# A change to a kernel

A Trainium2 kernel in raw Bass for eight cores. Each change is traced through the code before it is run; then its result is given, and at the end why.

## The inputs

From the reference program:

~~~python
D_MODEL = 1024
BATCH = 1
SEQ = 512
DEPTH = 2
CHUNK = 64
N_A_LAYERS = DEPTH // 2
N_B_LAYERS = DEPTH - N_A_LAYERS
D_FF = 2816
D_RNN = D_MODEL
LRU_BLOCKS = 4
LRU_BLOCK_W = D_RNN // LRU_BLOCKS
CONV_WIDTH = 4
LRU_C = 8.0
N_HEADS = 16
N_KV_HEADS = 2
HEAD_DIM = 64
Q_PER_KV = N_HEADS // N_KV_HEADS
WINDOW = 128
WINDOW_CHUNKS = WINDOW // CHUNK
BAND = WINDOW_CHUNKS * CHUNK
ROPE_THETA = 500000.0
ROPE_DIM = HEAD_DIM // 4
EPS = 1e-6
MASK_VALUE = -1e30
kernel_name = "yoco_rglru_swa_sink_macaron"
_drawn_inputs = setup_inputs
def setup_inputs(seed: int = 0) -> dict:
    key = jax.random.key(seed)
    ks = jax.random.split(key, 20)
    f32 = jnp.float32
    def nrm(k, shape, fan_in):
        return jax.random.normal(k, shape, f32) * (fan_in ** -0.5)
    def gain(k, shape):
        return 1.0 + 0.01 * jax.random.normal(k, shape, f32)
    a0 = jax.random.uniform(ks[10], (N_A_LAYERS, D_RNN), f32, 0.9, 0.999)
    return {
        "x": jax.random.normal(ks[0], (BATCH, SEQ, D_MODEL), f32),
        "ffn_norm": gain(ks[1], (DEPTH, 2, D_MODEL)),
        "ffn_w_gu": nrm(ks[2], (DEPTH, 2, D_MODEL, 2 * D_FF), D_MODEL),
        "ffn_w_down": nrm(ks[3], (DEPTH, 2, D_FF, D_MODEL), D_FF),
        "mix_norm": gain(ks[4], (DEPTH, D_MODEL)),
        "lru_w_in": nrm(ks[5], (N_A_LAYERS, D_MODEL, 2 * D_RNN), D_MODEL),
        "lru_conv_w": nrm(ks[6], (N_A_LAYERS, CONV_WIDTH, D_RNN), CONV_WIDTH),
        "lru_conv_b": 0.01 * jax.random.normal(ks[7], (N_A_LAYERS, D_RNN), f32),
        "lru_gate_w": nrm(ks[8], (N_A_LAYERS, 2, LRU_BLOCKS, LRU_BLOCK_W, LRU_BLOCK_W), LRU_BLOCK_W),
        "lru_gate_b": 0.01 * jax.random.normal(ks[9], (N_A_LAYERS, 2, D_RNN), f32),
        "lru_a_param": jnp.log(a0) - jnp.log1p(-a0),
        "lru_w_out": nrm(ks[11], (N_A_LAYERS, D_RNN, D_MODEL), D_RNN),
        "kv_norm": gain(ks[12], (D_MODEL,)),
        "w_kv": nrm(ks[13], (D_MODEL, 2 * N_KV_HEADS * HEAD_DIM), D_MODEL),
        "attn_w_q": nrm(ks[14], (N_B_LAYERS, D_MODEL, N_HEADS * HEAD_DIM), D_MODEL),
        "attn_sinks": 0.5 * jax.random.normal(ks[15], (N_B_LAYERS, N_HEADS), f32),
        "attn_w_o": nrm(ks[16], (N_B_LAYERS, N_HEADS * HEAD_DIM, D_MODEL), N_HEADS * HEAD_DIM),
        "final_norm": gain(ks[17], (D_MODEL,)),
    }
def setup_inputs(seed=0):
    import zlib
    import numpy as np
    out = dict(_drawn_inputs(seed))
    spreads = {}
    factors = {'ffn_norm': 6.748,
     'mix_norm': 8.0,
     'lru_conv_b': 3.726,
     'lru_gate_b': 8.0,
     'kv_norm': 31.914,
     'attn_sinks': 8.0,
     'final_norm': 32.96}
    for name, (base, spread) in spreads.items():
        noise = np.random.default_rng([zlib.crc32(name.encode()), seed]).standard_normal(out[name].shape)
        drawn = base * np.exp(spread * noise) if base else spread * noise
        out[name] = __import__('jax').numpy.asarray(drawn.astype(out[name].dtype))
    for name, factor in factors.items():
        out[name] = (out[name] * factor).astype(out[name].dtype)
    return out
~~~

## The kernel

This version passes the check below. Parts that the changes do not touch are left out, as marked.

~~~python
from contextlib import ExitStack
import numpy as np
import concourse.bass as bass
from concourse import mybir
F32 = mybir.dt.float32
F32R = mybir.dt.float32r
ALU = mybir.AluOpType
ACT = mybir.ActivationFunctionType
AX_X = mybir.AxisListType.X
CORES = 8
CHUNK_OF_CORE = (0, 7, 2, 5, 1, 6, 3, 4)
P = 128
S = 512
D = 1024
DT = D // P
F = 2816
FT = F // P
CHUNK = 64
BAND = 2 * CHUNK
OWN = S - CHUNK
# ... lines 21 to 28 left out
BLK = DT * P
HALF = BLK // 2
# ... lines 31 to 33 left out
PARTS = ((0, 6), (6, 8), (14, 8))
assert sum(n for _, n in PARTS) == FT
V_FFN, V_MIX, V_KV, V_FINAL, V_CONVW, V_CONVB, V_GATEB, V_A = 0, 32, 48, 56, 64, 96, 104, 120
V_SINK = 128
V_END = V_SINK + 8
T_ID, T_FOLD, T_KCOS, T_KSIN, T_QCOS, T_QSIN = 0, 128, 192, 208, 224, 240
T_RESET, T_MASK, T_END = 256, 264, 264 + 2 * BAND
# ... lines 41 to 49 stand in the diff
GU_BLOCKS = sum(CHUNK_BLOCKS)
FFN_BLOCKS = GU_BLOCKS + FT
KV_BLOCKS = 2
FFN = [OUT + DT, OUT + DT + FFN_BLOCKS]
# ... lines 54 to 59 left out
PROJ = [(OUT, DT, BAND, 1.0), (FFN[0] + GU_BLOCKS, FT, BAND, 0.5), (KV + KV_BLOCKS, FT, CHUNK, 0.5),
# ... lines 61 to 65 left out
GAINS = [(V_FFN + 8, BAND), (V_FFN + 16, CHUNK), (V_MIX + 8, CHUNK), (V_FFN + 24, CHUNK), (V_FINAL, CHUNK)]
SUMS = [2, 6, 10, 14, 16]
M_GATE, M_FFN, M_KV, M_Q = 0, (1, 2, 5), 3, 4
KV_STREAM = FFN[1] + 10
# ... lines 70 to 84 stand in the diff
def raw_places():
    windows = {(name, n): window for name, list_of in RAW_PLACES.items() for n, window in enumerate(list_of)}
    freed = {place: before for place, (before, _) in windows.items()}
    places = []
    for b in range(N_BLOCKS):
        free = [place for place, (before, until) in windows.items() if (before < 0 or before < b - LEAD) and b < until]
# ... lines 91 to 95 left out
LOADS = [sum(PLACE[n] == PLACE[b] for n in range(b + 1)) for b in range(N_BLOCKS)]
def chunk_ends(f):
    return {FFN[f] + sum(CHUNK_BLOCKS[:c + 1]) - 1: c for c in range(N_CHUNKS)}
def block_columns(b):
    for (_, n), at in zip(PARTS, DOWN1):
        if at <= b < at + DT:
            return n * P
    return BLK
def pieces(b):
    return [slice(0, HALF), slice(HALF, BLK)] if b == N_BLOCKS - 1 else [slice(0, block_columns(b))]
def rest_on_pool(b):
    return RING <= b < XB[2]
POOL_RESTS = {b: sum(rest_on_pool(n) for n in SPLITS if n < b) for b in SPLITS}
DVE_RESTS = {b: sum(not rest_on_pool(n) for n in SPLITS if n < b) for b in SPLITS}
# ... lines 110 to 113 left out
    half = ROPE // 2
    inv = np.power(np.float32(THETA), -np.arange(0, ROPE, 2, dtype=np.float32) / np.float32(ROPE)).astype(np.float32)
    for first, at in ((chunk - 1, T_KCOS), (chunk, T_QCOS)):
# ... lines 117 to 127 left out
def trunk_program(nc, x, params, weights, tables, out):
    with ExitStack() as ctx:
        def sb(name, shape, dt=F32, where=ctx):
            return where.enter_context(nc.sbuf_tensor(name, shape, dt))
        def sem(name):
            return ctx.enter_context(nc.semaphore(name))
        h = sb("h", [P, DT, S])
        raw_early = sb("raw_early", [P, RAW_EARLY, BLK])
        h_band = sb("h_band", [P, DT, BAND])
        rstd = sb("rstd", [P, S])
        sqsum = sb("sqsum", [P, S])
        sq = sb("sq", [P, 2, S])
        tmp = sb("tmp", [P, 4, S])
        tab = sb("tab", [P, T_END])
        vec = sb("vec", [P, V_END])
# ... lines 143 to 150 left out
        rs = sb("rs", [P, 8])
        with ExitStack() as part:
# ... lines 153 to 158 left out
            lru_x = sb("lru_x", [P, 4, S], where=part)
            band_g = sb("band_g", [P, DT, BAND], where=part)
            th = sb("th", [P, 2, S], where=part)
            lru_r = sb("lru_r", [P, 4, S], where=part)
            lru_i = sb("lru_i", [P, 4, S], where=part)
# ... lines 164 to 171 left out
        with ExitStack() as part:
# ... lines 173 to 175 left out
            silu_t = sb("silu_t", [P, 2, S], where=part)
            gu = sb("gu", [P, 2, 2, S], where=part)
            sqs = sb("sqs", [P, 2, BAND], where=part)
# ... lines 179 to 189 left out
        prob = gu[:, 1, :, :].rearrange("p a (u t) -> p a u t", t=BAND)
        prob_turned = silu_t[:, :, :].rearrange("p a (u t) -> p a u t", t=BAND)
        q_turned = po[:, 0:DT * CHUNK].rearrange("p (k t) -> p k t", t=CHUNK)
        gained = tmp[:, :, :].rearrange("p (n a) s -> p n (a s)", n=2).rearrange("p n (k t) -> p n k t", t=BAND)
        def raw(b):
# ... lines 195 to 199 left out
            if name == "last":
                return raw_last[:, :]
            if name.startswith("slot"):
# ... lines 203 to 209 stand in the diff
        hgv_hi, hgv_lo, actv_hi, actv_lo = (prefix(t) for t in (hg_hi, hg_lo, act_hi, act_lo))
        band_products = products[:, :].rearrange("p (k s) -> p k s", s=BAND)
        own_products = products[:, 0:FT * CHUNK].rearrange("p (k s) -> p k s", s=CHUNK)
# ... lines 213 to 219 stand in the diff
        asq = [tmp[:, 2 + t % 2, :] for t in range(DT)]
        k_turned = sqsum[:, :].rearrange("p (v a t) -> p v a t", v=KV_HEADS, a=2)
        raw_loaded = {place: sem("raw_loaded_" + place[0] + str(place[1])) for place in sorted(set(PLACE))}
# ... lines 223 to 231 left out
        w_used = sem("w_used")
# ... lines 233 to 240 left out
        hg_split = sem("hg_split")
# ... lines 242 to 244 left out
        band_copied = sem("band_copied")
        band_gained = sem("band_gained")
# ... lines 247 to 250 left out
        gate_drained = sem("gate_drained")
        lru_decay = sem("lru_decay")
        lru_starts = sem("lru_starts")
        lru_gated = sem("lru_gated")
        lru_m2 = sem("lru_m2")
# ... lines 256 to 261 stand in the diff
        proj_copied_a = sem("proj_copied_a")
        proj_copied_b = sem("proj_copied_b")
        proj_turned = sem("proj_turned")
# ... lines 265 to 271 left out
        rs_ready = sem("rs_ready")
# ... lines 273 to 304 left out
        def wait_taken(engine, b):
            if b in SPLITS:
                wait_rest(engine, b)
            else:
                engine.wait_ge(w_used, b + 1)
        def wait_left(engine, n):
            last = max(b for b in range(N_BLOCKS) if PLACE[b] == ("first", n))
            wait_taken(engine, last)
        def weight_rest(engine, unit, b, done):
            hi, lo = weight_slot(b)
            cols = slice(0, block_columns(b))
            engine.wait_ge(w_rounded, SPLITS.index(b) + 1)
# ... lines 317 to 324 left out
        def columns(tokens):
            return slice(S - tokens, S)
        @block.sync
        def _(sp):
            def load(b):
# ... lines 330 to 332 left out
                elif place == "act":
                    sp.wait_ge(w_used, LRU0)
                elif place == "prefix":
                    sp.wait_ge(hg_split, 2 * DT)
                    sp.wait_ge(band_copied, 1)
                elif place == "hg":
                    sp.wait_ge(w_used, XB[DT - 1] + 1)
                elif place.startswith("slot"):
                    sp.wait_ge(w_used, LAST_IN_SLOT[int(place[-1])] + 1)
                elif place == "last":
                    sp.wait_ge(y_product, len(Y_PIECES))
# ... lines 344 to 355 left out
        def _(pool):
# ... lines 357 to 359 left out
            def inverse_root(n):
                pool.wait_ge(ms_ready, n + 1)
                nc.gpsimd.tensor_tensor(rs[:, n:n + 1], mean_sq[:, n:n + 1], minus_half[:, :],
                                        ALU.pow).then_inc(rs_ready, 1)
# ... lines 364 to 373 left out
        def _(act):
            def round_weights(b):
                for n in split_behind(b):
                    if b >= 0:
                        act.wait_ge(w_used, b + 1)
                    cols = slice(0, block_columns(n))
                    act.wait_ge(raw_loaded[PLACE[n]], 16 * LOADS[n])
                    nc.scalar.activation(weight_slot(n)[0][:, cols], raw(n)[:, cols], ACT.Copy).then_inc(w_rounded, 1)
            def gain_head(gain, o):
                nc.scalar.activation(hgv_hi[:, o, :], h[:, o, :], ACT.Copy,
                                     scale=vec[:, gain + o:gain + o + 1]).then_inc(hg_rounded, 1)
            def square(norm, o):
                act.wait_ge(sq_summed, 9 * norm + o)
                nc.scalar.activation(sq[:, o % 2, :], h[:, o, :], ACT.Square).then_inc(squared, 1)
            def root(norm):
                act.wait_ge(rms_summed, norm + 1)
                nc.scalar.activation(rstd[:, :], bank[7][:, :], ACT.Sqrt, bias=eps[:, 0:1],
                                     scale=1.0 / D).then_inc(rooted, 1)
            act.dma_start(vec[:, :], params).then_inc(params_loaded, 16)
# ... lines 393 to 396 left out
            act.dma_start(tab[:, :], tables).then_inc(tables_loaded, 16)
            act.wait_ge(params_loaded, 16)
            for o in range(DT):
                act.wait_ge(x_loaded[o], 16)
                gain_head(V_FFN, o)
                if o == 0:
                    round_weights(-RING)
            round_weights(1 - RING)
            for o in range(DT):
                square(0, o)
                if o in (3, 7):
                    round_weights(2 + o // 4 - RING)
            act.wait_ge(consts_set, 2)
            root(0)
            for part, (first, tiles) in enumerate(PARTS):
                for t in range(tiles):
                    b = GU1[part] + 2 * t
                    n = first + t
                    act.wait_ge(drained, b + 1)
                    nc.scalar.activation(tmp[:, 1, :], tmp[:, 0, :], ACT.Silu).then_inc(silu_done, 1)
                    round_weights(b)
# ... lines 418 to 424 stand in the diff
                    b = DOWN1[part] + o
                    if part == len(PARTS) - 1:
                        act.wait_ge(drained, b + 1)
                        square(1, o)
                        gain_head(V_MIX, o)
                    round_weights(b)
            def first_tap(t):
                if t in (0, 2):
                    wait_left(act, t // 2)
                if t >= 4:
                    act.wait_ge(w_used, GATE[(t - 4) // 2] + 1)
                    act.wait_ge(lru_gated, t - 3)
                act.wait_ge(drained, LRU0 + t + 1)
                nc.scalar.activation(lru_x[:, t % 4, :], xpad[:, t % 2, 0:S], ACT.Identity,
                                     bias=vec[:, V_CONVB + t:V_CONVB + t + 1],
                                     scale=vec[:, V_CONVW + t:V_CONVW + t + 1]).then_inc(conv_first, 1)
            def gate(hb, n):
                g, t = n // 2, 2 * hb + n % 2
# ... lines 443 to 449 stand in the diff
                    act.wait_ge(gate_done, 3 * hb + n + 1)
                else:
                    act.wait_ge(w_used, GATE[hb] + 1)
                nc.scalar.activation((lru_i if g else lru_r)[:, t % 4, :], gate_bank(hb, n)[:, :], ACT.Tanh,
                                     bias=half_gate_b[:, 8 * g + t:8 * g + t + 1],
                                     scale=0.5).then_inc(gate_drained, 1)
            def decay(t):
                if t == 0:
                    wait_left(act, 3)
                if t >= 2:
                    act.wait_ge(lru_m2, t - 1)
# ... lines 461 to 466 stand in the diff
                decay(2 * hb)
                decay(2 * hb + 1)
            def roots_m2(hb):
                for t in (2 * hb, 2 * hb + 1):
                    act.wait_ge(lru_m2, t + 1)
                    nc.scalar.activation(m2[t], m2[t], ACT.Sqrt, scale=0.25).then_inc(lru_root, 1)
            nc.scalar.activation(warm[:, :], ones[:, 0:1], ACT.Sqrt)
            root(1)
            act.wait_ge(lru_const, LRU_CONST_STEPS)
            round_weights(XB[0])
# ... lines 477 to 489 stand in the diff
            gate(0, 2)
            gate(0, 3)
            roots_m2(0)
            first_tap(4)
            round_weights(XB[4])
            first_tap(5)
            round_weights(XB[5])
            gate(1, 0)
            gate(1, 1)
# ... lines 499 to 506 stand in the diff
            decays(2)
# ... lines 508 to 513 stand in the diff
            gate(3, 2)
            gate(3, 3)
            roots_m2(3)
            def projection_step(p, i):
                first, blocks, tokens, scale = PROJ[p]
                if i == A_END[p]:
                    act.wait_ge(w_used, first + i + 1)
                    nc.scalar.activation(po[:, 0:HALF], bank[4][:, :], ACT.Copy).then_inc(proj_copied_a, 1)
# ... lines 522 to 525 left out
            def squares(p, half):
                tokens = PROJ[p][2]
                tiles = slice(4 * half, 4 * half + 4)
                act.wait_ge(h_added, 2 * p + half + 1)
                nc.scalar.activation(stream_sq[:, tiles, 0:tokens], h_band[:, tiles, BAND - tokens:BAND],
                                     ACT.Square).then_inc(own_squared, 1)
            def ffn(f):
                p = (1, 2, 4)[f]
                ends = chunk_ends(f)
                def drain_gates(b):
                    c = ends[b]
                    cols = CHUNKS[c][1]
                    act.wait_ge(w_used, b + 1)
                    act.wait_ge(rs_ready, M_FFN[f] + 1)
                    column = rs[:, M_FFN[f]:M_FFN[f] + 1]
                    nc.scalar.activation(silu_t[:, c % 2, 0:cols], bank[2 * (c % 2)][:, 0:cols], ACT.Silu,
                                         scale=column).then_inc(g_drained, 1)
# ... lines 543 to 574 left out
            def attention():
# ... lines 576 to 599 left out
                act.wait_ge(w_used, Q + 4)
                nc.scalar.activation(q_tok[:, 0:HALF], bank[0][:, :], ACT.Copy).then_inc(q_drained, 1)
# ... lines 602 to 622 left out
            nc.scalar.activation(last_rstd[:, 0, :], bank[0][:, 0:CHUNK], ACT.Sqrt, bias=eps[:, 0:1],
                                 scale=1.0 / D).then_inc(rooted, 1)
# ... lines 625 to 628 left out
        def _(dve):
            def split_weights(b):
                for n in split_behind(b):
                    if not rest_on_pool(n):
                        weight_rest(dve, nc.vector, n, w_rest_dve)
            def add_square(norm, o):
                dve.wait_ge(squared, DT * norm + o + 1)
                dve.wait_ge(sq_summed, 9 * norm + o + 1)
                nc.vector.tensor_tensor(sqsum[:, :], sqsum[:, :], sq[:, o % 2, :], ALU.add).then_inc(sq_summed, 1)
            def gain_rest(norm, gain, o):
                dve.wait_ge(hg_rounded, DT * norm + o + 1)
                nc.vector.scalar_tensor_tensor(hgv_lo[:, o, :], h[:, o, :], vec[:, gain + o:gain + o + 1],
                                               hgv_hi[:, o, :].bitcast(F32), ALU.mult,
                                               ALU.subtract).then_inc(hg_split, 1)
# ... lines 643 to 646 left out
            def drain_scaled(dst, b, g):
                dve.wait_ge(w_used, b + 1)
# ... lines 649 to 654 left out
            def lru_constants():
# ... lines 656 to 674 left out
                lc_op(nc.vector.tensor_scalar(nsink[:, :], vec[:, V_SINK:V_SINK + 8], -1.0, None, ALU.mult))
                lc_op(nc.vector.tensor_scalar(half_gate_b[:, :], vec[:, V_GATEB:V_GATEB + 2 * DT], 0.5, None, ALU.mult))
# ... lines 677 to 679 left out
            for o in range(DT):
                gain_rest(0, V_FFN, o)
                if o == 0:
                    split_weights(-RING)
            split_weights(1 - RING)
            for o in range(DT):
                add_square(0, o)
                if o in (3, 7):
                    split_weights(2 + o // 4 - RING)
            invert(0)
            for part, (first, tiles) in enumerate(PARTS):
                for t in range(tiles):
                    b, n = GU1[part] + 2 * t, first + t
                    drain_scaled(tmp[:, 0, :], b, b)
                    split_weights(b)
                    drain_scaled(tmp[:, 2, :], b + 1, b + 1)
                    dve.wait_ge(silu_done, n + 1)
                    dve.wait_ge(drained, b + 2)
                    nc.vector.tensor_tensor(tmp[:, 3, :], tmp[:, 1, :], tmp[:, 2, :], ALU.mult).then_inc(act_product, 1)
                    split_weights(b + 1)
# ... lines 700 to 706 stand in the diff
                    nc.vector.memset(sqsum[:, :], 0.0).then_inc(sq_summed, 1)
                for o in range(DT):
                    b = DOWN1[part] + o
                    dve.wait_ge(w_used, b + 1)
                    nc.vector.scalar_tensor_tensor(h[:, o, :], bank[b % BANKS][:, :], 0.5, h[:, o, :], ALU.mult,
                                                   ALU.add).then_inc(drained, 1)
                    if last and o:
                        add_square(1, o - 1)
                        gain_rest(1, V_MIX, o - 1)
                    if not last:
                        split_weights(b)
            dve.wait_ge(drained, LRU0)
# ... lines 719 to 735 stand in the diff
                    dve.wait_ge(conv_done, t - 1)
                nc.vector.tensor_tensor(xpad[:, t % 2, CONV - 1:CONV - 1 + S], bank[2 + t % 2][:, :], rstd[:, :],
                                        ALU.mult).then_inc(drained, 1)
            def conv(t):
                dve.wait_ge(conv_first, t + 1)
                x_out = lru_x[:, t % 4, :]
                for k in range(1, CONV):
                    if k > 1:
                        dve.wait_ge(conv_step, (CONV - 2) * t + k - 1)
# ... lines 745 to 766 stand in the diff
                    dve.wait_ge(lru_root, t + 1)
                    dve.wait_ge(lru_gated, t + 1)
                    nc.vector.tensor_tensor(u, m2[t], u, ALU.mult).then_inc(lru_u, 1)
                    dve.wait_ge(lru_u, t + 1)
# ... lines 771 to 785 stand in the diff
            drain_conv_input(0)
            split_weights(XB[0])
            conv(0)
            drain_conv_input(1)
# ... lines 790 to 824 stand in the diff
                tiles = slice(4 * half, 4 * half + 4)
                dve.wait_ge(proj_turned, 2 * p + half + 1)
                nc.vector.scalar_tensor_tensor(
                    h_band[:, tiles, cols], bank[6 + half][:, 0:4 * tokens].rearrange("p (k t) -> p k t", t=tokens),
                    scale, h_band[:, tiles, cols], ALU.mult, ALU.add).then_inc(h_added, 1)
                gain, t = GAINS[p]
                dve.wait_ge(h_added, 2 * p + half + 1)
                nc.vector.tensor_tensor(
                    gained[:, 0, tiles, 0:t], h_band[:, tiles, BAND - t:BAND],
                    vec[:, gain + 4 * half:gain + 4 * half + 4].unsqueeze(2).broadcast_to([P, 4, t]),
                    ALU.mult).then_inc(h_gained, 1)
            def sum_squares(p, half):
# ... lines 837 to 839 left out
                nc.vector.tensor_reduce(sqs[:, half, 0:tokens], stream_sq[:, 4 * half:4 * half + 4, 0:tokens]
                                        .rearrange("p k t -> p t k"), AX_X, ALU.add).then_inc(own_summed, 1)
                if steps == 2:
                    dve.wait_ge(own_summed, SUMS[p] - 2 * steps + half * steps + 1)
                    nc.vector.tensor_scalar(sqd[:, half, :, :], sqs[:, half, tokens - CHUNK:tokens].unsqueeze(1)
                                            .broadcast_to([P, 2, CHUNK]), 1.0, None, ALU.mult).then_inc(own_summed, 1)
            def projection_step(p, i):
                first, blocks, tokens, scale = PROJ[p]
# ... lines 848 to 851 left out
            def projection_end(p):
                first, blocks, tokens, scale = PROJ[p]
                dve.wait_ge(w_used, first + blocks)
                nc.vector.tensor_scalar(po[:, HALF:D], bank[5][:, :], 1.0, None, ALU.mult).then_inc(proj_copied_b, 1)
# ... lines 856 to 859 left out
            def mean_square(n):
# ... lines 861 to 863 left out
                nc.vector.tensor_scalar(mean_sq[:, n:n + 1], bank[7][:, n:n + 1], 1.0 / D, EPS, ALU.mult,
                                        ALU.add).then_inc(ms_ready, 1)
            def rotate(heads, n_heads, cos, first, at=0):
# ... lines 867 to 875 left out
                dve.wait_ge(rope_step, first + 3)
                nc.vector.tensor_tensor(heads[:, :, 0:ROPE], a, b, ALU.add).then_inc(rope_step, 1)
                dve.wait_ge(rope_step, first + 4)
            def keys_and_values():
                dve.wait_ge(w_used, KV + KV_BLOCKS)
                dve.wait_ge(rs_ready, M_KV + 1)
                nc.vector.tensor_scalar(kv_tok[:, :, :, :].rearrange("p a v d -> p (a v d)"), bank[0][:, 0:2 * P],
                                        rs[:, M_KV:M_KV + 1], None, ALU.mult).then_inc(kv_drained, 1)
# ... lines 884 to 891 left out
            def ffn(f):
                p = (1, 2, 4)[f]
                ends = chunk_ends(f)
                def drain_chunk(b):
                    c = ends[b]
                    n, cols = N_CHUNKS * f + c, CHUNKS[c][1]
                    dve.wait_ge(w_used, b + 1)
                    dve.wait_ge(rs_ready, M_FFN[f] + 1)
# ... lines 900 to 937 left out
            def attention():
                def largest(i):
# ... lines 940 to 947 left out
                    nc.vector.tensor_tensor(arg, vec[:, V_SINK + 4 * i:V_SINK + 4 * i + 4], neg,
                                            ALU.add).then_inc(soft_step, 1)
                def normalize(i):
                    es, sums, den, inv = (stat[:, i, r, :] for r in range(3, 7))
                    dve.wait_ge(exped, i + 1)
                    nc.vector.tensor_tensor(den, sums, es, ALU.add).then_inc(norm_step, 1)
# ... lines 954 to 965 left out
                dve.wait_ge(w_used, Q + DT)
                dve.wait_ge(q_drained, 1)
                nc.vector.tensor_scalar(q_tok[:, HALF:D], bank[1][:, :], 1.0, None, ALU.mult).then_inc(q_drained, 1)
                rotate_queries(1)
                dve.wait_ge(rs_ready, 5)
# ... lines 971 to 991 left out
            for tiles in OUT_HALVES:
                nc.vector.tensor_tensor(gained[:, 1, tiles, 0:CHUNK], gained[:, 0, tiles, 0:CHUNK],
                                        last_rstd[:, 1, :].unsqueeze(1).broadcast_to([P, DT // 2, CHUNK]),
                                        ALU.mult).then_inc(out_ready, 1)
        @block.tensor
        def _(pe):
            ident = tab[:, T_ID:T_ID + P]
            fold = tab[:, T_FOLD:T_FOLD + CHUNK]
# ... lines 1000 to 1010 left out
            def ring_group(b, k_tiles, x_hi, x_lo, ready):
                if b >= BANKS:
                    pe.wait_ge(drained, b + 1 - BANKS)
                wait_rest(pe, b)
                group(weight_slot(b), bank[b % BANKS], k_tiles, x_hi, x_lo, ready, w_used)
            def sum_prefix_squares(norm):
                pe.wait_ge(sq_summed, 9 * (norm + 1))
# ... lines 1018 to 1029 stand in the diff
            def conv_inputs(t):
                pe.wait_ge(drained, LRU0 + t - 1)
                wait_rest(pe, XB[t])
                group(weight_slot(XB[t]), bank[2 + t % 2], DT, hgv_hi, hgv_lo,
                      (lambda k: pe.wait_ge(hg_split, DT + k + 1)) if t == 0 else None, w_used)
            def wait_loaded(b):
                pe.wait_ge(raw_loaded[PLACE[b]], 16 * LOADS[b])
            def gate_up_block(b, n_k, k0, x, dst, cols, ready):
                wait_loaded(b)
                for k in range(k0, k0 + n_k):
                    if ready is not None:
                        ready(k)
                    for n in range(2):
                        at = (2 * (k - k0) + n) * cols
                        mm = nc.tensor.matmul(dst[n * CHUNK:(n + 1) * CHUNK, 0:cols], x[:, k, :], raw(b)[:, at:at + cols],
                                              start=(k == 0), stop=(k == DT - 1))
                mm.then_inc(w_used, 1)
            def paired_block(b, k0, k_tiles, x, dst, ready):
                wait_loaded(b)
                for n in range(2):
# ... lines 1050 to 1052 left out
                    mm = nc.tensor.matmul(dst[n * CHUNK:(n + 1) * CHUNK, :], x[:, k0 + n, :],
                                          raw(b)[:, n * HALF:(n + 1) * HALF], start=(k0 == 0), stop=(k0 + 2 == k_tiles))
                mm.then_inc(w_used, 1)
            def whole_block(b, n_k, k0, k_tiles, x, banks, cols, ready):
                wait_loaded(b)
                groups = len(banks)
                for k in range(k0, k0 + n_k):
                    if ready is not None:
                        ready(k)
                    for n, dst in enumerate(banks):
                        at = ((k - k0) * groups + n) * cols
                        mm = nc.tensor.matmul(dst[:, 0:cols], x[:, k, :], raw(b)[:, at:at + cols], start=(k == 0),
                                              stop=(k == k_tiles - 1))
                mm.then_inc(w_used, 1)
            def key_value_block(n):
                wait_loaded(KV + n)
                for k in range(4 * n, 4 * n + 4):
                    at = (k - 4 * n) * 2 * P
                    mm = nc.tensor.matmul(bank[0][:, 0:2 * P], gained[:, 1, k, :], raw(KV + n)[:, at:at + 2 * P],
                                          start=(k == 0), stop=(k == DT - 1))
                mm.then_inc(w_used, 1)
            def gates(hb):
                wait_loaded(GATE[hb])
                pe.wait_ge(conv_done, 2 * hb + 2)
                for n in range(4):
                    g, ot = n // 2, n % 2
                    if hb == 3 and n < 2:
                        pe.wait_ge(drained, LRU0 + DT - 1 + n)
                    elif hb:
                        pe.wait_ge(gate_drained, 4 * (hb - 1) + n + 1)
                    for k in range(2):
                        at = g * 512 + k * 256 + ot * P
                        mm = nc.tensor.matmul(gate_bank(hb, n)[:, :], raw(GATE[hb])[:, at:at + P],
                                              lru_x[:, (2 * hb + k) % 4, :], start=(k == 0), stop=(k == 1))
                    mm.then_inc(gate_done if n < 3 else w_used, 1)
            def turn_gate(half):
                pe.wait_ge(gelu_done, half + 1)
                for k in range(4):
                    at = (4 * half + k) * P
                    mm = nc.tensor.transpose(bank[half][:, k * P:(k + 1) * P], gate_tok[:, at:at + P], ident)
                mm.then_inc(gate_turned, 1)
            def keep_clock(n):
                for _ in range(n):
                    nc.tensor.matmul(bank[5][:, 0:2 * BAND], ident, tab[:, T_MASK:T_END], start=True, stop=True)
            conv_inputs(0)
# ... lines 1098 to 1111 stand in the diff
            conv_inputs(4)
            conv_inputs(5)
            gates(1)
# ... lines 1115 to 1121 stand in the diff
                return nc.tensor.matmul(dst, src, fold, start=True, stop=True)
            def turn_projection(p, half):
                tokens = PROJ[p][2]
                pe.wait_ge((proj_copied_a, proj_copied_b)[half], p + 1)
                for k in range(4):
                    at = (4 * half + k) * P
                    mm = turn(bank[6 + half][:, k * tokens:(k + 1) * tokens], po[:, at:at + P], tokens)
                mm.then_inc(proj_turned, 1)
            def project(p, x, ready, after=None):
                first, blocks, tokens, scale = PROJ[p]
                for i, (half, k) in enumerate(HALVES[p]):
                    if tokens == BAND:
                        whole_block(first + i, 2, k, blocks, x, bank[4 + half:5 + half], HALF, ready)
                    else:
                        paired_block(first + i, k, blocks, x, bank[4 + half], ready)
                    if after is not None:
                        after(first + i)
                    if i == A_END[p] + (2 if blocks == FT else 1):
                        turn_projection(p, 0)
# ... lines 1141 to 1146 left out
            def ffn(f):
                p = (0, 1, 3)[f]
                tokens = BAND if f == 0 else CHUNK
# ... lines 1150 to 1204 left out
                project((1, 2, 4)[f], own_products if f else band_products,
                        lambda k: pe.wait_ge(products_ready, N_CHUNKS * f + k * P // S + 1), after_projection)
            def attention():
                def fold_queries(i):
                    pe.wait_ge(rope_step, 8 + 4 * i)
                    for k in range(4):
                        at = i * HALF + k * P
# ... lines 1212 to 1226 left out
                def values(i):
                    pe.wait_ge(probs_ready, i + 1)
                    for u in range(4):
                        mm = nc.tensor.transpose(bank[i][:, u * BAND:(u + 1) * BAND], prob[:, i, u, :], ident)
# ... lines 1231 to 1247 left out
                mask(1)
                fold_queries(1)
                scores(1)
# ... lines 1251 to 1257 stand in the diff
            project(3, own_o, lambda k: pe.wait_ge(o_ready, k // 4 + 1))
            ffn(2)
            turn_projection(4, 1)
            pe.wait_ge(own_summed, SUMS[-1])
# ... lines 1262 to 1265 left out
def weight_stream(inputs):
# ... lines 1267 to 1270 left out
    def put_rows(first, w):
# ... lines 1272 to 1274 left out
        stream[first:first + n] = flat.reshape(n, per, P, w.shape[1]).transpose(0, 2, 1, 3).reshape(n, P, BLK)
    def put_halves(first, w, order):
        for i, (half, k) in enumerate(order):
            part = w[k * P:(k + 2) * P, half * HALF:(half + 1) * HALF]
            stream[first + i] = part.reshape(2, P, HALF).transpose(1, 0, 2).reshape(P, BLK)
    w_gu, w_down = inputs["ffn_w_gu"].reshape(4, D, 2 * F), inputs["ffn_w_down"].reshape(4, F, D)
    for (first, tiles), gu, down in zip(PARTS, GU1, DOWN1):
        for n in range(2 * tiles):
            put_tile(gu + n, w_gu[0], (first + n // 2) * P + (F if n % 2 else 0))
# ... lines 1284 to 1289 left out
    for hb in range(4):
# ... lines 1291 to 1331 left out
~~~

## The check

Each version is built for the chip and then run in the instruction-level simulator with its race detector on. The run must end, and the outputs must be finite and agree with the reference within bounds. A version can fail by a data race, a semaphore race, a deadlock, NaN or inf, wrong values, a read of memory that it has not written, or a refusal by the build. The simulator fills memory that was never written with NaN and refuses most reads of bytes that still belong to an earlier tile. The race detector takes semaphore waits and drains, with what follows from them, as order. Queue order serves between TensorE's matmuls and transposes, except in the row-tile case below; on another engine it does not order a compute instruction's write after an earlier compute instruction's read, whatever the distance. It also counts as data races, when nothing orders them, two engines on one PSUM bank and 32-partition quadrant, reads included; two matmuls from different row tiles of one tiling mode into one bank and quadrant; and two Pool instructions in which different Q7 cores both read or both write the same 16 partitions, the cores being counted from each operand's start partition. A wait on an engine's compute instruction covers its earlier compute instructions. Most reads of SBUF or PSUM bytes last written under another tensor's name are refused, padding included.

## Change 1, to the kernel above

~~~diff
--- before.py
+++ after.py
@@ -41,9 +41,9 @@
 GU1 = [sum(2 * n + DT for _, n in PARTS[:i]) for i in range(len(PARTS))]
 DOWN1 = [GU1[i] + 2 * n for i, (_, n) in enumerate(PARTS)]
 LRU0 = DOWN1[-1] + DT
-XB = [LRU0 + n for n in (0, 1, 10, 11, 13, 14, 16, 17)]
-YB = [LRU0 + 2 + n for n in range(DT)]
-GATE = [LRU0 + n for n in (12, 15, 18, 19)]
+XB = [LRU0 + n for n in (0, 1, 2, 3, 5, 6, 8, 9)]
+YB = [LRU0 + 11 + n for n in range(DT)]
+GATE = [LRU0 + n for n in (4, 7, 10, 19)]
 OUT = GATE[-1] + 1
 CHUNKS = [(c * S, min(S, F - c * S)) for c in range(-(-F // S))]
 CHUNK_BLOCKS = [DT * 2 * n // BLK for _, n in CHUNKS]
@@ -70,15 +70,17 @@
 TURN_BEHIND = 4
 HALF_B_BEHIND = (0, 1, 0)
 LRU_CONST_STEPS = 27
+SQUARED_ON_DVE = (4, 5, 6, 7)
+DECAYS = [sum(2 if n in SQUARED_ON_DVE else 3 for n in range(t)) for t in range(DT + 1)]
 SPLITS = [*range(LRU0), *XB]
 W_SLOT = {b: n % RING for n, b in enumerate(SPLITS)}
-for late, same in ((6, 4), (7, 5)):
-    W_SLOT[XB[late]] = W_SLOT[XB[same]]
+for t in range(2, DT):
+    W_SLOT[XB[t]] = W_SLOT[XB[t - 2]]
 SPLIT_BEHIND = {b: max((n for n in SPLITS if n < b and W_SLOT[n] == W_SLOT[b]), default=b - RING) for b in SPLITS}
 LAST_IN_SLOT = [max(b for b in SPLITS if W_SLOT[b] == n) for n in range(RING)]
 LEAD = 9
 RAW_PLACES = {"early": [(-1, N_BLOCKS)] * RAW_EARLY, "more": [(-1, N_BLOCKS)] * 3,
-              "first": [(-1, until) for until in (LRU0 + 2, XB[3] + 1, LRU0 + 2, XB[3] + 1, XB[3] + 1, XB[5] + 1,
+              "first": [(-1, until) for until in (LRU0 + 2, XB[3] + 1, XB[3] + 1, XB[3] + 1, XB[3] + 1, XB[5] + 1,
                                                   XB[3] + 1, XB[5] + 1, LRU0 + 2)],
               "act": [(LRU0 - 1, N_BLOCKS)] * 8, "prefix": [(LRU0, N_BLOCKS)] * 4, "hg": [(XB[DT - 1], N_BLOCKS)] * 8,
               "last": [(OUT + 4, N_BLOCKS)]} | {"slot" + str(n): [(LAST_IN_SLOT[n], N_BLOCKS)] * 2 for n in range(RING)}
@@ -203,7 +205,7 @@
                 return raw_ring[:, int(name[-1]) + n * RING, :]
             return {"hg": raw_hg, "act": raw_act, "first": raw_first, "more": raw_more}[name][:, n, :]
         bank = [ctx.enter_context(nc.psum_tensor(f"bank{n}", [P, S], F32)) for n in range(8)]
-        Y_PIECES = tuple(slice(t, t + 2) for t in range(0, DT, 2))
+        Y_PIECES = (slice(0, 4), slice(4, 6), slice(6, 8))
         OUT_HALVES = (slice(0, DT // 2), slice(DT // 2, DT))
         def prefix(t):
             return t[:, :].rearrange("p (k s) -> p k s", k=DT)
@@ -213,7 +215,7 @@
         band_x = gained[:, 0, :, :]
         own_x = gained[:, 0, :, 0:CHUNK]
         own_o = own_products[:, 0:DT, :]
-        gate_tok = sq[:, :, :].rearrange("p a s -> p (a s)")
+        gate_tok = band_g[:, :, :].rearrange("p k t -> p (k t)")
         y_f32 = sq[:, :, :].rearrange("p a (t s) -> p (a t) s", s=BAND)
         stream_sq = sq[:, :, :].rearrange("p a s -> p (a s)").rearrange("p (k t) -> p k t", t=BAND)
         m2 = [tmp[:, t % 2, :] for t in range(DT)]
@@ -256,6 +258,8 @@
         lru_root = sem("lru_root")
         lru_u = sem("lru_u")
         lru_scanned = sem("lru_scanned")
+        lru_banded = sem("lru_banded")
+        lru_squared = sem("lru_squared")
         gelu_done = sem("gelu_done")
         gate_turned = sem("gate_turned")
         y_product = sem("y_product")
@@ -418,7 +422,7 @@
                     round_weights(b + 1)
                     act.wait_ge(act_product, n + 1)
                     nc.scalar.activation(actv_hi[:, t, :], tmp[:, 3, :], ACT.Copy).then_inc(act_rounded, 1)
-                    if n == 0:
+                    if n == PARTS[0][1]:
                         act.wait_ge(lru_const, 2)
                         nc.scalar.activation(lc[:, 2, :], lc[:, 1, :], ACT.Exp, scale=-1.0).then_inc(lru_const_exp, 1)
                 for o in range(DT):
@@ -443,7 +447,7 @@
                 if hb < 2 and n % 2 == 0:
                     wait_left(act, 4 + 2 * g + hb)
                 if t >= 4 and g == 0:
-                    act.wait_ge(y_product, (t - 4) // 2 + 1)
+                    act.wait_ge(lru_banded, t - 3)
                 elif t >= 4:
                     act.wait_ge(lru_scanned, t - 3)
                 if n < 3:
@@ -461,6 +465,8 @@
                 act.wait_ge(gate_drained, 4 * (t // 2) + t % 2 + 1)
                 r = lru_r[:, t % 4, :]
                 for dst, fn, row in ((th[:, t % 2, :], ACT.Tanh, 10), (asq[t], ACT.Exp, 3), (r, ACT.Exp, 11)):
+                    if row == 3 and t in SQUARED_ON_DVE:
+                        continue
                     nc.scalar.activation(dst, r, fn, bias=lc[:, row, t:t + 1],
                                          scale=lc[:, row, t:t + 1]).then_inc(lru_decay, 1)
             def decays(hb):
@@ -477,13 +483,10 @@
             first_tap(0)
             round_weights(XB[1])
             first_tap(1)
-            act.wait_ge(rs_ready, 1)
-            act.wait_ge(w_used, YB[-1] + 1)
-            for half in range(2):
-                nc.scalar.activation(gate_tok[:, half * S:(half + 1) * S], bank[half][:, :], ACT.Gelu_apprx_tanh,
-                                     scale=rs[:, 0:1]).then_inc(gelu_done, 1)
             first_tap(2)
+            round_weights(XB[2])
             first_tap(3)
+            round_weights(XB[3])
             gate(0, 0)
             gate(0, 1)
             decays(0)
@@ -499,8 +502,8 @@
             decays(1)
             gate(1, 2)
             gate(1, 3)
+            first_tap(6)
             roots_m2(1)
-            first_tap(6)
             first_tap(7)
             gate(2, 0)
             gate(2, 1)
@@ -508,6 +511,11 @@
             gate(2, 2)
             gate(2, 3)
             roots_m2(2)
+            act.wait_ge(rs_ready, 1)
+            act.wait_ge(w_used, YB[-1] + 1)
+            for half in range(2):
+                nc.scalar.activation(gate_tok[:, half * S:(half + 1) * S], bank[half][:, :], ACT.Gelu_apprx_tanh,
+                                     scale=rs[:, 0:1]).then_inc(gelu_done, 1)
             gate(3, 0)
             gate(3, 1)
             decays(3)
@@ -700,7 +708,7 @@
                     dve.wait_ge(act_rounded, n + 1)
                     nc.vector.tensor_tensor(actv_lo[:, t, :], tmp[:, 3, :], actv_hi[:, t, :].bitcast(F32),
                                             ALU.subtract).then_inc(act_split, 1)
-                    if n == 0:
+                    if n == PARTS[0][1]:
                         lru_constants()
                 last = part == len(PARTS) - 1
                 if last:
@@ -719,17 +727,16 @@
             nc.vector.tensor_scalar(h_band[:, :, :], h[:, :, columns(BAND)], 1.0, None, ALU.mult).then_inc(band_copied, 1)
             gain_rest(1, V_MIX, DT - 1)
             add_square(1, DT - 1)
-            wait_left(dve, 2)
-            dve.wait_ge(band_copied, 1)
-            nc.vector.tensor_tensor(band_g[:, :, :], h_band[:, :, :],
-                                    vec[:, V_MIX:V_MIX + DT].unsqueeze(2).broadcast_to([P, DT, BAND]),
-                                    ALU.mult).then_inc(band_gained, 1)
-            split_weights(DOWN1[-1] + DT - 2)
-            split_weights(DOWN1[-1] + DT - 1)
             dve.wait_ge(ms_summed, 1)
             nc.vector.tensor_scalar(mean_sq[:, 0:1], bank[6][:, 0:1], 1.0 / D, EPS, ALU.mult,
                                     ALU.add).then_inc(ms_ready, 1)
             invert(1)
+            def gain_band():
+                wait_left(dve, 2)
+                dve.wait_ge(band_copied, 1)
+                nc.vector.tensor_tensor(band_g[:, :, :], h_band[:, :, :],
+                                        vec[:, V_MIX:V_MIX + DT].unsqueeze(2).broadcast_to([P, DT, BAND]),
+                                        ALU.mult).then_inc(band_gained, 1)
             def drain_conv_input(t):
                 dve.wait_ge(w_used, XB[t] + 1)
                 if t >= 2:
@@ -745,22 +752,31 @@
                     nc.vector.scalar_tensor_tensor(
                         x_out, xpad[:, t % 2, k:k + S], vec[:, V_CONVW + 8 * k + t:V_CONVW + 8 * k + t + 1], x_out,
                         ALU.mult, ALU.add).then_inc(conv_step if k < CONV - 1 else conv_done, 1)
-            def recurrence_inputs(hb):
-                for t in (2 * hb, 2 * hb + 1):
-                    dve.wait_ge(lru_decay, 3 * t + 2)
-                    if t >= 2:
-                        dve.wait_ge(lru_u, t - 1)
-                    nc.vector.scalar_tensor_tensor(m2[t], asq[t], 1.0, th[:, t % 2, :], ALU.add,
-                                                   ALU.mult).then_inc(lru_m2, 1)
-                    dve.wait_ge(lru_decay, 3 * t + 3)
-                    starts = lru_r[:, t % 4, :].rearrange("p (c s) -> p c s", s=CHUNK)[:, :, 0]
-                    nc.vector.tensor_tensor(starts, starts, tab[:, T_RESET:T_RESET + S // CHUNK],
-                                            ALU.mult).then_inc(lru_starts, 1)
+            def recurrence_inputs(t):
+                if t >= 2:
+                    dve.wait_ge(lru_u, t - 1)
+                if t in SQUARED_ON_DVE:
+                    dve.wait_ge(lru_decay, DECAYS[t + 1])
+                    nc.vector.tensor_tensor(asq[t], lru_r[:, t % 4, :], lru_r[:, t % 4, :],
+                                            ALU.mult).then_inc(lru_squared, 1)
+                    dve.wait_ge(lru_squared, SQUARED_ON_DVE.index(t) + 1)
+                else:
+                    dve.wait_ge(lru_decay, DECAYS[t] + 2)
+                nc.vector.scalar_tensor_tensor(m2[t], asq[t], 1.0, th[:, t % 2, :], ALU.add,
+                                               ALU.mult).then_inc(lru_m2, 1)
+                dve.wait_ge(lru_decay, DECAYS[t + 1])
+                starts = lru_r[:, t % 4, :].rearrange("p (c s) -> p c s", s=CHUNK)[:, :, 0]
+                nc.vector.tensor_tensor(starts, starts, tab[:, T_RESET:T_RESET + S // CHUNK],
+                                        ALU.mult).then_inc(lru_starts, 1)
+            def gated_input(t):
+                dve.wait_ge(gate_drained, 4 * (t // 2) + 3 + t % 2)
+                nc.vector.scalar_tensor_tensor(lru_i[:, t % 4, :], lru_i[:, t % 4, :], 1.0, lru_x[:, t % 4, :],
+                                               ALU.add, ALU.mult).then_inc(lru_gated, 1)
             def gated_inputs(hb):
                 for t in (2 * hb, 2 * hb + 1):
-                    dve.wait_ge(gate_drained, 4 * hb + 3 + t % 2)
-                    nc.vector.scalar_tensor_tensor(lru_i[:, t % 4, :], lru_i[:, t % 4, :], 1.0, lru_x[:, t % 4, :],
-                                                   ALU.add, ALU.mult).then_inc(lru_gated, 1)
+                    recurrence_inputs(t)
+                for t in (2 * hb, 2 * hb + 1):
+                    gated_input(t)
             def scans(hb):
                 for t in (2 * hb, 2 * hb + 1):
                     u = lru_i[:, t % 4, :]
@@ -771,15 +787,18 @@
                     dve.wait_ge(lru_starts, t + 1)
                     nc.vector.tensor_tensor_scan(lru_r[:, t % 4, :], lru_r[:, t % 4, :], u, 0.0, ALU.mult,
                                                  ALU.add).then_inc(lru_scanned, 1)
+                    dve.wait_ge(lru_scanned, t + 1)
+                    nc.vector.tensor_scalar(y_f32[:, t, :], lru_r[:, t % 4, columns(BAND)], 1.0, None,
+                                            ALU.mult).then_inc(lru_banded, 1)
             def product(piece):
                 tiles = Y_PIECES[piece]
                 half = tiles.start // 4
                 at = (tiles.start - 4 * half) * BAND
                 dve.wait_ge(gate_turned, half + 1)
-                dve.wait_ge(lru_scanned, tiles.stop)
-                nc.vector.tensor_tensor(y_f32[:, tiles, :], lru_r[:, tiles.start % 4:tiles.start % 4 + 2, columns(BAND)],
-                                        bank[half][:, at:at + 2 * BAND].rearrange("p (k t) -> p k t", t=BAND),
-                                        ALU.mult).then_inc(y_product, 1)
+                dve.wait_ge(lru_banded, tiles.stop)
+                nc.vector.tensor_tensor(y_f32[:, tiles, :], y_f32[:, tiles, :],
+                                        bank[half][:, at:at + (tiles.stop - tiles.start) * BAND]
+                                        .rearrange("p (k t) -> p k t", t=BAND), ALU.mult).then_inc(y_product, 1)
             wait_left(dve, 8)
             nc.vector.memset(xpad[:, :, 0:CONV - 1], 0.0)
             dve.wait_ge(tables_loaded, 16)
@@ -790,35 +809,33 @@
             split_weights(XB[1])
             conv(1)
             drain_conv_input(2)
+            split_weights(XB[2])
             conv(2)
             drain_conv_input(3)
+            split_weights(XB[3])
             conv(3)
-            recurrence_inputs(0)
             gated_inputs(0)
             scans(0)
-            product(0)
             drain_conv_input(4)
             split_weights(XB[4])
             conv(4)
             drain_conv_input(5)
             split_weights(XB[5])
             conv(5)
-            recurrence_inputs(1)
             gated_inputs(1)
-            scans(1)
-            product(1)
             drain_conv_input(6)
             conv(6)
+            scans(1)
             drain_conv_input(7)
             conv(7)
-            recurrence_inputs(2)
+            gain_band()
             gated_inputs(2)
             scans(2)
+            gated_inputs(3)
+            product(0)
+            product(1)
+            scans(3)
             product(2)
-            recurrence_inputs(3)
-            gated_inputs(3)
-            scans(3)
-            product(3)
             def add_half(p, half):
                 first, blocks, tokens, scale = PROJ[p]
                 cols = slice(BAND - tokens, BAND)
@@ -1018,12 +1035,13 @@
                 nc.tensor.matmul(bank[7][:, :], ones[:, :], sqsum[:, :], start=True, stop=True
                                  ).then_inc(rms_summed, 1)
             pe.wait_ge(consts_set, 3)
+            def sum_between(k):
+                if k == DT // 2:
+                    sum_prefix_squares(0)
             for part, (first, tiles) in enumerate(PARTS):
                 for n in range(2 * tiles):
                     b = GU1[part] + n
-                    ring_group(b, DT, hgv_hi, hgv_lo, lambda k: pe.wait_ge(hg_split, k + 1))
-                    if b == 1:
-                        sum_prefix_squares(0)
+                    ring_group(b, DT, hgv_hi, hgv_lo, sum_between if b == 3 else lambda k: pe.wait_ge(hg_split, k + 1))
                 for o in range(DT):
                     b = DOWN1[part] + o
                     ring_group(b, tiles, actv_hi, actv_lo, lambda k: pe.wait_ge(act_split, first + k + 1))
@@ -1098,14 +1116,8 @@
             sum_prefix_squares(1)
             nc.tensor.matmul(bank[6][:, 0:1], sqsum[:, columns(BAND)], ones[:, 0:1], start=True, stop=True
                              ).then_inc(ms_summed, 1)
-            conv_inputs(1)
-            pe.wait_ge(band_gained, 1)
-            for k in range(DT):
-                whole_block(YB[k], 1, k, DT, band_g, bank[0:2], HALF, None)
-            conv_inputs(2)
-            turn_gate(0)
-            turn_gate(1)
-            conv_inputs(3)
+            for t in range(1, 4):
+                conv_inputs(t)
             pe.wait_ge(rooted, 2)
             pe.wait_ge(ms_ready, 1)
             gates(0)
@@ -1115,7 +1127,12 @@
             conv_inputs(6)
             conv_inputs(7)
             gates(2)
+            pe.wait_ge(band_gained, 1)
+            for k in range(DT):
+                whole_block(YB[k], 1, k, DT, band_g, bank[0:2], HALF, None)
             gates(3)
+            turn_gate(0)
+            turn_gate(1)
             def turn(dst, src, tokens):
                 if tokens == BAND:
                     return nc.tensor.transpose(dst, src, ident)
@@ -1251,7 +1268,7 @@
                 keep_clock(14)
                 values(0)
                 values(1)
-            project(0, y_f32, lambda k: pe.wait_ge(y_product, k // 2 + 1))
+            project(0, y_f32, lambda k: pe.wait_ge(y_product, max(1, k // 2)))
             ffn(0)
             ffn(1)
             attention()
~~~

### Trace

1. Hunks in order.
- Block order: XB = LRU0+(0,1,2,3,5,6,8,9), YB = LRU0+11..18, GATE = LRU0+(4,7,10,19).
- `SQUARED_ON_DVE` and `DECAYS` are new; XB[t] shares the weight slot of XB[t-2]; one entry of the "first" windows is rewritten.
- `Y_PIECES` becomes 0:4, 4:6, 6:8. `gate_tok` moves from `sq` to `band_g`.
- Semaphores `lru_banded` and `lru_squared` are new.
- The LRU constants move to n == 6 on ACT and DVE.
- ACT: gates wait on `lru_banded`, Exp row 3 is skipped for t>=4, Gelu goes behind `roots_m2(2)`, `first_tap(6)` goes before `roots_m2(1)`.
- DVE: `gain_band` goes after `conv(7)`; square, band copy and products are regrouped.
- PE: the sum of squares falls inside block 3; the Y blocks follow `gates(2)`; the turns follow `gates(3)`; the projection wait is `max(1, k // 2)`.

2. Does `w_used` still count in block order? PARTS gives GU1 = 0, 20, 44 and DOWN1 = 12, 36, 60, so LRU0 = 68. PE runs XB 68,69,70,71, gates(0) 72, XB 73,74, gates(1) 75, XB 76,77, gates(2) 78, YB 79..86, gates(3) 87, then OUT = 88. This is exactly the index order, one increment per block, so every `w_used >= b + 1` keeps its meaning.

3. Weight slots. The initial calls on -RING .. 3-RING fill four slots. XB0 and XB1 are split indices 68 and 69, in slots 0 and 1; the later XB blocks alternate between these. SPLIT_BEHIND is XB2→XB0, up to XB7→XB5. ACT calls `round_weights` for XB0..XB5 and DVE calls `split_weights` for XB0..XB5, each once. Nothing stands behind 66 or 67 now, so the removed DVE calls lose no split. `RING <= b < XB[2]` still gives 68 and 69 to Pool. The overwrite of a slot by ACT waits `w_used, b + 1`; the low half follows through `w_rounded`. LAST_IN_SLOT is 76, 77, 66, 67, matching the slot loads. This closes.

4. Can a "first" wait need a split that its own engine has not reached? Windows with XB[3]+1 admit blocks up to 71. `first_tap(2)` waits place 1, possibly block 71; ACT rounds 71 in `round_weights(XB[1])` before tap 1, and DVE splits it before `conv(1)`. `first_tap(0)` waits place 0, at most block 69, which Pool splits. Windows with XB[5]+1 admit up to 74; places 5 and 7 are waited at gate(1,0) and gate(1,2), after ACT and DVE have passed `(XB[3])`. Place 2 is waited in `gain_band`, far later. No cycle. The choice in lines 91 to 95 is left out, but "early" and "more" are always in the free list.

5. Sum inside block 3. `sum_between` fires at k = 4, waiting `sq_summed` 9. Does block 3 need a drain first? The guard is `b >= BANKS`; BANKS itself is left out. The passing wait `drained, LRU0 + t - 1` lets t = 0 write bank 2 after block 66 and t = 1 write bank 3 after block 67; that fits BANKS = 4, where 66 % 4 = 2. Block 3 then needs no drain. Its weight is split after `add_square(0, 7)` without the root. The sum goes to bank 7 and leaves bank 3's accumulation flags alone. Every hg tile was waited for in block 0. `group` is left out; it receives a per-k callback as before.

6. Constants at n = 6. DVE enters after `act_split` of n = 6; ACT has already passed `act_rounded` of the same n and meets `lru_const, 2`. It is the same pairing one part later, and the consumer wait `LRU_CONST_STEPS` stands after it. Closed.

7. First LRU half, for a cycle. PE conv_inputs(2) needs XB2, rounded after XB0. ACT then does taps 1, 2, round XB2, tap 3, round XB3. DVE drains 2 before waiting for that rounding, and drains 3 before waiting for the next. gates(0) needs conv_done 2. DVE gated_inputs(0) needs `lru_decay` 2 and 3 for t = 0, then roots_m2(0) serves scans(0). Tap 4 needs `lru_gated` 1, w_used 73 and drained 73; all come.

8. Middle trip. DVE does gated_inputs(1), drain 6, conv 6, scans(1). ACT runs tap 6 before roots_m2(1), so conv(6) gets `conv_first` 7 before scans(1) needs `lru_root` 3. Tap 6 needs `lru_gated` 3, w_used 76 and drained 75, all upstream. Tap 7 follows the roots; drain 7 follows scans(1), whose roots ACT has issued. No loop.

9. Last trip. DVE issues `gain_band` before gated_inputs(2). PE finishes gates(2), waits `band_gained`, runs Y, then gates(3). ACT runs Gelu at w_used 87, then gate(3,0). gates(3) needs drained 75 and 76 and `gate_drained` 11 and 12, all before Gelu on ACT. turn_gate needs `gelu_done`; product(0) needs `gate_turned`, after gated_inputs(3), whose gates PE has issued. All of it proceeds.

10. Squares on DVE. DECAYS = 0,3,6,9,12,14,16,18,20. For t = 4 DVE waits `lru_u` 3, then `lru_decay` 14, and writes `tmp[:, 2, :]`. Could this race with the read of asq[2]? `lru_u` 3 follows `lru_root` 3, which followed `lru_m2` 3, the completion of that read. The square's result is waited through `lru_squared` 1, which also orders the later in-place `starts` write after the square's read of `lru_r`. For t = 7 the waits are `lru_u` 6, `lru_decay` 20, `lru_squared` 4. ACT's th write waits `lru_m2, t - 1`. The square of exp(x) equals exp(2x), within rounding.

11. `y_f32` lies in `sq`, now written from scans(0). The old DVE read in `add_square(1, 7)` is ordered by `sq_summed` 18 at PE and DVE's `ms_summed` wait. ACT's writes of sq come before that read by `squared`. The copy waits `lru_scanned, t + 1`. gate t = 4 overwrites lru_r[0] after `lru_banded` 1, and t = 7 after 4. These close the read hazard.

12. `gate_tok` in `band_g`. Gelu writes after w_used 87, so the last Y read is complete. turn_gate(0) overwrites bank 0 after `gelu_done` 1, turn_gate(1) bank 1 after 2. Bank 0 and 1's older drains are covered by drained 68 in conv_inputs(1). `gate_bank` is left out; the former schedule held the turned gate in banks 0 and 1 during gates(1) to (3), and its drains for hb = 3, n < 2 point to banks 2 and 3.

13. Products. Piece 0 reads four BAND tiles, 512 columns of bank 0; piece 1 takes bank 1 columns 0:256; piece 2 takes 256:512. Each has one PSUM input and one SBUF input, which the Trainium skill's PSUM page allows for VectorE, and its `lru_banded` waits are 4, 6, 8. PE waits are 1 for k = 0..3, 2 for 4,5, 3 for 6,7. The "last" load uses `len(Y_PIECES)` = 3, matching the total. Project(0) writes banks 4 and 5 after product(0), which follows gate drains 15 and 16, so ACT's reads are over.

14. Weighing. Counts, slots and banks agree and no cycle appears. The riskiest new access is the DVE write of `y_f32` and `asq` over old contents, closed by `ms_summed` and `lru_u, t - 1`; next is Gelu into `band_g`, closed by `w_used, YB[-1] + 1`. The residual doubt is in the omitted `group`, `BANKS` and placement lines. The forecast is a pass.

Verdict before the run: it passes the check (chance of passing: 88 in 100).

### Result

The version passed the check. It also gave the right result on a Trainium2 chip.

## Why change 1 passed

A near version deadlocked:

~~~text
DeadlockException: Deadlock detected!
simulate(): machine quiescent with 29 timeline(s) still parked — deadlock:
  core 0 I-1340: parked on SemWait { wait: SyncWait { sync_type: semaphore, id: 166, ant_name: Some("w_used"), wait_mode: sem_ge_imm, wait_value: Some(94), wait_reg: None }, receive_overhead_ns: 8 }
  core 0 I-2090: parked on SemWait { wait: SyncWait { sync_type: semaphore, id: 200, ant_name: Some("proj_turned"), wait_mode: sem_ge_imm, wait_value: Some(1), wait_reg: None }, receive_overhead_ns: 7 }
[cut]
~~~

From that version to this one:

~~~diff
--- before.py
+++ after.py
@@ -1269,5 +1269,5 @@
                 values(0)
                 values(1)
-            project(0, y_f32, lambda k: pe.wait_ge(y_product, k // 2 + 1))
+            project(0, y_f32, lambda k: pe.wait_ge(y_product, max(1, k // 2)))
             ffn(0)
             ffn(1)
~~~

The place most easily broken is the count between products and projection. `Y_PIECES` now has three slices, and each `product(piece)` adds one to `y_product`, so that semaphore ends at 3 (code).

The near version kept `k // 2 + 1`. `project(0, y_f32, ...)` runs `whole_block` over two k at a time and calls `ready(k)`. For k = 6 and 7 PE then waits for 4, which no increment supplies. OUT is 88, and ACT's `act.wait_ge(w_used, first + i + 1)` with value 94 waits for block 93, i = 5. PE never finishes it, so `proj_copied_a` stays unset, `turn_projection(0, 0)` does not run, and `add_half`'s wait for `proj_turned` 1 parks. Matching these two waits to I-1340 and I-2090 is likely; the cut message does not show PE's own wait.

The passing line `max(1, k // 2)` gives 1 for k = 0..3, 2 for 4 and 5, 3 for 6 and 7. These are the pieces 0:4, 4:6, 6:8, so each read of `y_f32` follows its product. The deciding rule comes from the code: a wait may not exceed the increments its semaphore receives, and must cover the piece read.

The trace in hindsight. The forecast was right. Step 13 decided it: it counted three pieces and matched the waits 1, 2 and 3 to the k tiles, which is just what the near version missed; step 14 ranked other accesses as riskiest. Steps 4, 5, 10 and 12 lean on left-out lines: the selection of raw places, `BANKS` and `group`, the rows of `lc` behind the squared exponential, and `gate_bank`. The pass settles these doubts for the checker, and the chip run gave the right result.

To carry over. When a change regroups a product into fewer pieces with one increment each, recount every wait on that semaphore: the largest must not exceed the number of pieces, and each must cover the piece its reader touches.
